# A change to a kernel

A Trainium2 kernel in raw Bass. Each change is traced through the code before it is run; then its result is given, and at the end why.

## The inputs

From the reference program:

~~~python
D_MODEL = 1024
BATCH = 1
SEQ = 2048
DEPTH = 1
CHUNK = 64
Q_BLOCK = 128
EPS = 1e-6
N_HEADS_A = 8
N_KV_A = 2
HEAD_DIM = 64
ROT_DIM = HEAD_DIM // 4
ROPE_THETA = 500000.0
N_IDX_HEADS = 8
IDX_DIM = 32
IDX_ROT_DIM = IDX_DIM // 4
TOPK_MAX = 256
WIDTH_A = N_HEADS_A * HEAD_DIM
POOL_WINDOWS = (2, 4, 8, 16)
N_POOL_GROUPS = 4
POOL_GROUP_DIM = 128
WIDTH_B = N_POOL_GROUPS * POOL_GROUP_DIM
N_BRANCHES = 2
SPLIT_SIZES = (
    WIDTH_A,
    N_KV_A * HEAD_DIM,
    N_KV_A * HEAD_DIM,
    N_IDX_HEADS * IDX_DIM,
    IDX_DIM,
    N_IDX_HEADS,
    WIDTH_A,
    WIDTH_B,
    WIDTH_B,
    N_BRANCHES * D_MODEL,
)
D_IN = int(sum(SPLIT_SIZES))
SPLIT_POINTS = [int(s) for s in np.cumsum(SPLIT_SIZES)[:-1]]
N_Q_HEADS = 8
N_KV_HEADS = 2
GQ = N_Q_HEADS // N_KV_HEADS
WINDOW = 128
BLOCK = 128
ROPE_THETA_2 = 10000.0
D_A = N_Q_HEADS * HEAD_DIM
D_KV = N_KV_HEADS * HEAD_DIM
CHUNK_2 = 128
N_GROUPS = 4
D_B = D_MODEL // 2
GROUP_W = D_B // N_GROUPS
NEG = -1e30
def setup_inputs(seed=0):
    out = dict(first_inputs(seed))
    for name, value in second_inputs(seed + 1).items():
        if name != "x":
            out[name + "_2"] = value
    return out
def setup_inputs(seed=0):
    import zlib
    import numpy as np
    out = dict(_drawn_inputs(seed))
    spreads = {}
    factors = {'norm_g': 5.422,
     'merge_bias': 8.0,
     'q_norm_g': 8.0,
     'k_norm_g': 8.0,
     'g_post_2': 33.744,
     'sinks_2': 200.0,
     'ln_v_g_2': 64.0,
     'ln_v_b_2': 200.0,
     'b_ada_2': 8.0,
     'g_pre_2': 8.0,
     'b_s_2': 33.89,
     'w_proj_a_2': 6.49}
    for name, (base, spread) in spreads.items():
        noise = np.random.default_rng([zlib.crc32(name.encode()), seed]).standard_normal(out[name].shape)
        drawn = base * np.exp(spread * noise) if base else spread * noise
        out[name] = __import__('jax').numpy.asarray(drawn.astype(out[name].dtype))
    for name, factor in factors.items():
        out[name] = (out[name] * factor).astype(out[name].dtype)
    return out
~~~

## The kernel

This version passes the check below. Parts that the changes do not touch are left out, as marked.

~~~python
from contextlib import ExitStack
import numpy as np
import concourse.bass as bass
from concourse import mybir
ALU = mybir.AluOpType
ACT = mybir.ActivationFunctionType
F32 = mybir.dt.float32
F32R = mybir.dt.float32r
BF16 = mybir.dt.bfloat16
F16 = mybir.dt.float16
I32 = mybir.dt.int32
U32 = mybir.dt.uint32
AX = mybir.AxisListType.X
DS = bass.ds
P = 128
SEQ = 2048
D = 1024
T = SEQ // P
KD = D // P
BANK = 512
GROUPS = SEQ // BANK
HD = 64
NH = 8
NKV = 2
REP = NH // NKV
# ... lines 26 to 31 left out
LOWEST = -3.0e38
# ... lines 33 to 35 left out
THIRD = 356
# ... lines 37 to 47 left out
    def __init__(self, eng, sem, base=0):
        self.eng, self.sem, self.base, self.n = eng, sem, base, 0
# ... lines 50 to 55 left out
def spread(ap, dim, n):
    a = ap.unsqueeze(dim)
    shape = list(a.shape)
    shape[dim] = n
    return a.to_broadcast(shape)
class Ctx:
    pass
def phase_constants(c, stack):
    nc = c.nc
    sb, ps, sem = c.alloc(stack, "c0")
# ... lines 66 to 71 left out
    loaded, zeroed, dve_chain = sem("loaded"), sem("zeroed"), sem("dve")
    ang_ready, tables = sem("angr"), sem("tables")
    NLOADS = 10
    with nc.Block() as block:
# ... lines 76 to 78 left out
                def load(out, src):
                    sp.dma_start(out, src).then_inc(loaded, 16)
# ... lines 81 to 91 left out
        def _(pool):
            nc.gpsimd.memset(c.ident[:], 0.0).then_inc(zeroed, 1)
# ... lines 94 to 112 left out
        def _(dve):
            step = Counter(dve, dve_chain)
            dve.wait_ge(loaded, 16 * NLOADS)
# ... lines 116 to 135 left out
            nc.vector.tensor_scalar(mirrored[:], mirrored[:], float(np.float32(np.pi / 2)), None,
                                    ALU.add).then_inc(ang_ready, 1)
# ... lines 138 to 142 left out
def modulation(c, sb, ps, sem):
# ... lines 144 to 153 left out
    col = ps("col", [P, BANK])
# ... lines 155 to 157 left out
    def load_rows(sp):
        with nc.allow_non_contiguous_dma(reason="a few KB of parameters"):
# ... lines 160 to 162 left out
            sp.dma_start(gate_b[:], c.b_ada_2[0:1, 2 * D:3 * D].to_broadcast([P, D])).then_inc(c_loaded, 16)
            sp.dma_start(g_post[:], c.g_post_2.to_broadcast([P, D])).then_inc(c_loaded, 16)
# ... lines 165 to 190 left out
        step = Counter(dve, ada_chain)
# ... lines 192 to 221 left out
def phase_tokens(c, stack, second):
    SCALE, H, PROJECT, HEADS, PACK, TURN = range(6)
    nc = c.nc
    sb, ps, sem = c.alloc(stack, "t2" if second else "t1")
# ... lines 226 to 228 left out
    if second:
        pieces = [(0, 0, 768), (VB2, 768, 512)]
# ... lines 231 to 233 left out
    else:
        pieces = [(0, 0, 3 * THIRD)]
# ... lines 236 to 254 left out
    qT = sb("qT_slot", [P, 2, NH, P], F32R)
# ... lines 256 to 291 left out
    SEED = 2
    STORES = 3 if second else 4
    def done(eng, name, t):
# ... lines 295 to 311 left out
    with nc.Block() as block:
        @block.sync
        def _(sp):
            if second:
                with nc.allow_non_contiguous_dma(reason="parameters"):
                    sp.dma_start(bs_row[:].rearrange("p g t -> p (g t)"),
                                 c.b_s_2.rearrange("o g t -> o (g t)").to_broadcast([P, 4 * P])).then_inc(setup, 16)
                    sp.dma_start(ws[:], c.w_s_2[0].rearrange("g t s -> t g s")).then_inc(setup, 16)
            def load_x(t, slot, used):
                row, before = t * P, t + 1 + SEED - 2
                sp.wait_ge(s["xs_done"], before)
                sp.wait_ge(s["ss_done"], before)
# ... lines 324 to 349 left out
            def store_turned(t, slot, used):
                tile, row, now = t, t * P, t + 1 + SEED
                sp.wait_ge(s["out_act_a"], now)
                sp.dma_start(c.qT[DS(tile, 1)].rearrange("o p n -> (o p) n"),
                             f32(qT[:, slot]).rearrange("p h t -> p (h t)")).then_inc(out_stored[slot], 16)
# ... lines 355 to 368 left out
            for slot in (0, 1):
                sp.wait_ge(h_stored[slot], 16 * T // 2)
                sp.wait_ge(v_stored[slot], 16 * T // 2)
                sp.wait_ge(out_stored[slot], 16 * STORES * T // 2)
# ... lines 373 to 430 left out
        def _(act):
# ... lines 432 to 434 left out
            def split_weights():
                for k in range(KD):
                    act.wait_ge(w_loaded[k % 2], 16 * len(pieces) * (k // 2 + 1))
# ... lines 438 to 463 left out
            def head_squares(t, slot, used):
# ... lines 465 to 470 left out
                else:
                    reuse(act, "ssh_done", t, 1)
                    nc.scalar.activation(sq[:], pj[:, slot, 0:QK * HD].rearrange("p (h w) -> p h w", h=QK), ACT.Square,
                                         scale=HD ** -0.5
# ... lines 475 to 497 left out
            def turned_q(t, slot, used):
# ... lines 499 to 501 left out
                nc.scalar.activation(qT[:, slot], pk_ps[:, 0:NH, :], ACT.Copy).then_inc(s["out_act_a"], 1)
# ... lines 503 to 512 left out
        def _(dve):
# ... lines 514 to 539 left out
            def sums(t, slot, used):
                done(dve, "sq_done", t)
                nc.vector.tensor_reduce(ss_head[:], sq[:], AX, ALU.add).then_inc(s["ssh_done"], 1)
            def heads(t, slot, used):
# ... lines 544 to 547 left out
                if second:
# ... lines 549 to 552 left out
                    nc.vector.tensor_scalar(gv[:], gelu, mean[:, slot, 0:1], None, ALU.add).then_inc(s["mean_done"], 1)
# ... lines 554 to 579 left out
            def spatial(t, slot, used):
# ... lines 581 to 584 left out
                nc.vector.tensor_tensor(gv[:], gv[:], c.lnv[:, 1, :], ALU.add).then_inc(s["vn_done"], 1)
# ... lines 586 to 601 left out
            def turned_k(t, slot, used):
# ... lines 603 to 605 left out
                nc.vector.tensor_copy(kT[:, slot], pk_ps[:, NH:NH + 2 * NKV, :]).then_inc(s["out_dve_a"], 1)
# ... lines 607 to 620 left out
        def _(pe):
# ... lines 622 to 633 left out
            def products(t, slot, some):
                for w0, p0, n in some:
                    for k in range(KD):
                        if isinstance(t, int) and t == 0 and w0 == 0:
                            pe.wait_ge(w_lo_done[k % 2], k // 2 + 1)
                        hi, lo = hT[:, slot, 0, k, :], hT[:, slot, 1, k, :]
# ... lines 640 to 663 left out
            def turn_rest(t, slot, used):
                done(pe, "out_act_a", t)
                done(pe, "out_dve_a", t)
                if second:
                    for g in range(4):
                        hi, lo = vn[:, 0, g * P:(g + 1) * P], vn[:, 1, g * P:(g + 1) * P]
# ... lines 670 to 686 left out
KEYS = 1024
def phase_first(c, stack):
    nc = c.nc
    sb, ps, sem = c.alloc(stack, "p1")
# ... lines 691 to 693 left out
    PLACES = [(p, 0) for p in range(LEAD)] + [(p, 1) for p in range(LEAD)] + \
        [(p, g) for p in range(LEAD, CHUNKS - LEAD) for g in range(UNITS)] + \
        [(p, 0) for p in range(CHUNKS - LEAD, CHUNKS)] + [(p, 1) for p in range(CHUNKS - LEAD, CHUNKS)]
    N_HALF = len(PLACES)
# ... lines 698 to 701 left out
    def unit_of(n):
        half, at = divmod(n, N_HALF)
        place, g = PLACES[at]
# ... lines 705 to 714 left out
    TILES = [list(a) + list(b) for a, b in BATCHES]
    REGION = [sum((i + 1) * P for i in TILES[0][:b]) for b in range(NB)]
    HEADS = [[(b, i, k0, min(KEYS, (i + 1) * P - k0), h) for b, i in enumerate(tiles) for k0 in range(0, (i + 1) * P, KEYS)
              for h in range(IH)] for tiles in TILES]
    N_HEADS = len(HEADS[0])
    IDX_UNITS = [(0, 21), (57, 77)]
    TRY_UNITS = [(21, 57), (77, 107)]
# ... lines 722 to 724 left out
        return min(x for x, head in enumerate(HEADS[half]) if head[0] == b)
    def ends_tile(half, x):
        return x + 1 == N_HEADS or HEADS[half][x + 1][0] != HEADS[half][x][0]
    def slices(half, x):
        lo, hi = IDX_UNITS[half]
        return max(0, (hi - lo) * KD * (x + 1 - FROM[half]) // (N_HEADS - FROM[half]))
    def beside_head(half, x, lag):
        lo, hi = IDX_UNITS[half]
        return [n for n in range(lo, hi) if slices(half, x - lag - 1) < (n - lo + 1) * KD <= slices(half, x - lag)]
    def beside_try(half, j):
        lo, hi = TRY_UNITS[half]
# ... lines 736 to 750 left out
    mask = sb("mask", [P, SEQ], BF16)
# ... lines 752 to 782 left out
    with nc.Block() as block:
        @block.sync
        def _(sp):
            def load_w(m):
# ... lines 787 to 789 left out
                col = (GA1 if kind == "g" else ZA1) + k * P
# ... lines 791 to 812 left out
            def store_mask(half, b):
                i = TILES[half][b]
                sp.wait_ge(mask_ready, half * NB + b + 1)
                sp.dma_start(c.mask[i * P:(i + 1) * P, 0:(i + 1) * P], mask[:, 0:(i + 1) * P]).then_inc(mask_stored, 16)
            def unit(n):
# ... lines 818 to 835 left out
            sp.dma_start(c.mask[0:P, 0:P], edge[:, P:2 * P]).then_inc(edge_stored, 16)
            sp.dma_start(c.mask[P:2 * P, 0:2 * P], edge[:]).then_inc(edge_stored, 16)
# ... lines 838 to 878 left out
        def _(act):
# ... lines 880 to 884 left out
            def unit(n):
# ... lines 886 to 898 left out
            def head(half, x):
# ... lines 900 to 905 left out
            def count(half, j):
                act.wait_ge(cand_ready, half * TRIES + j + 1)
                unread = relu[:].rearrange("p s n -> p (s n)").bitcast(mybir.dt.int8)
                for b in range(NACT):
                    w, o = (TILES[half][b] + 1) * P, REGION[b]
                    last = nc.scalar.activation(unread[:, o:o + w], isc[:, o:o + w], ACT.Sign, scale=-1.0,
                                                bias=level[:, b:b + 1], accum_out=counts[:, b:b + 1])
                last.then_inc(counted, 1)
            def sides(half, b):
# ... lines 915 to 919 left out
                nc.scalar.activation(side[:, e % 2, 0:w], isc[:, o:o + w], ACT.Sign, scale=-1.0, bias=level[:, b:b + 1],
                                     accum_out=balance[:, b:b + 1]).then_inc(signed, 1)
# ... lines 922 to 940 left out
            for b in range(NB):
                sides(1, b)
                if b < N_UNITS - TRY_UNITS[1][1]:
                    unit(TRY_UNITS[1][1] + b)
        @block.vector
        def _(dve):
# ... lines 947 to 950 left out
            def unit(n):
# ... lines 952 to 957 left out
            def head(half, x):
                b, i, k0, n, h = HEADS[half][x]
                e = half * N_HEADS + x
                o = REGION[b] + k0
# ... lines 962 to 965 left out
                else:
                    dve.wait_ge(summed, e)
                    nc.vector.scalar_tensor_tensor(out=acc, in0=r, scalar=w, in1=acc, op0=ALU.mult, op1=ALU.add
                                                   ).then_inc(summed, 1)
                if ends_tile(half, x):
                    dve.wait_ge(summed, e + 1)
                    nc.vector.memset(isc[0:CHUNK, o + n - CHUNK:o + n], LOWEST)
            def count(half, b, op):
                w, o = (TILES[half][b] + 1) * P, REGION[b]
                unread, at = [(ranks, 0), (keep, 0), (keep, 2 * BANK + BANK), (ranks, 0), (ranks, 4 * BANK), (keep, 0), (keep, 4 * BANK)][b]
                return nc.vector.tensor_scalar(unread[:].bitcast(mybir.dt.uint8)[:, at:at + w], isc[:, o:o + w],
                                               level[:, b:b + 1], None, op, ALU.add, accum_out=counts[:, b:b + 1])
            def begin(half, step):
# ... lines 979 to 984 left out
            def attempt(half, j, step):
# ... lines 986 to 990 left out
                if j == 0:
                    step(nc.vector.tensor_scalar(turned_bits[:], enough[:], -1.0, None, ALU.add))
# ... lines 993 to 1000 left out
            def settle(half, step):
                nc.vector.memset(upd[:], 1)
                step(nc.vector.memset(wanted[:], float(TOPK)))
                step(nc.vector.tensor_tensor(cand[:], prefix[:], upd[:], ALU.add))
# ... lines 1005 to 1009 left out
                step(nc.vector.tensor_tensor(prefix[:, 0:NACT], prefix[:, 0:NACT], upd[:, 0:NACT], ALU.add))
                step(nc.vector.tensor_tensor(level[:].bitcast(I32), prefix[:], turned_bits[:], ALU.bitwise_xor))
                nc.vector.sem_inc(fixed, 1)
            def make_mask(half, b, step):
# ... lines 1014 to 1018 left out
                nc.vector.tensor_scalar(spare[:, b:b + 1], balance[:, b:b + 1], 0.5, float(TOPK - n / 2), ALU.mult, ALU.add)
                step(nc.vector.tensor_scalar(keep[:, 0:n], s, 0.0, None, ALU.is_equal))
                step(nc.vector.tensor_tensor_scan(ranks[:, 0:n], c.ones[:, 0:1].to_broadcast([P, n]), keep[:, 0:n], 0.0,
                                                  ALU.mult, ALU.add))
                step(nc.vector.scalar_tensor_tensor(out=room[:, b:b + 1], in0=ranks[:, n - 1:n], scalar=0.5,
                                                    in1=spare[:, b:b + 1], op0=ALU.mult, op1=ALU.add))
# ... lines 1025 to 1029 left out
                nc.vector.tensor_scalar(mask[:, 0:n], keep[:, 0:n], 1.0, NEG, ALU.is_lt, ALU.mult).then_inc(mask_ready, 1)
            search, finish = Counter(dve, chain_s), Counter(dve, chain_f)
            for half in range(2):
                for x in range(N_HEADS):
# ... lines 1034 to 1036 left out
                    head(half, x)
                    if half == 0 and x - 2 in SPLIT_AT:
                        low_part(SPLIT_AT.index(x - 2))
                    for n in beside_head(half, x, 2):
                        unit(n)
                for n in beside_head(half, N_HEADS, 2) + beside_head(half, N_HEADS + 1, 2):
                    unit(n)
                begin(half, search)
                for j in range(TRIES):
                    attempt(half, j, search)
                    for n in beside_try(half, j):
                        unit(n)
# ... lines 1049 to 1052 left out
        def _(pe):
            def products(n, k):
                half, place, g, _, _ = unit_of(n)
                m = half * CHUNKS + place
# ... lines 1057 to 1061 left out
                if place == 0:
                    pe.wait_ge(h_loaded[g][k], 16 * (half + 1))
                hi, lo = hT[:, 0, k, g * BANK:(g + 1) * BANK], hT[:, 1, k, g * BANK:(g + 1) * BANK]
                wh, wl = w_hi[:, m % SLOTS_W, k, :], w_lo[:, m % SLOTS_W, k, :]
                nc.tensor.matmul(pr[n % NPR][:], wh, hi, start=(k == 0), stop=False)
                nc.tensor.matmul(pr[n % NPR][:], wh, lo, start=False, stop=False)
# ... lines 1068 to 1070 left out
            def head(half, x):
                b, _, k0, n, h = HEADS[half][x]
                e, q = half * N_HEADS + x, half * NB + b
                if e == 0:
                    pe.wait_ge(ki_loaded, 16)
                if k0 == 0 and h == 0:
                    pe.wait_ge(qi_loaded[q % 2], 16 * (q // 2 + 1))
                if e >= 2:
                    pe.wait_ge(relued, e - 1)
                for j in range(0, n, BANK):
                    w = min(BANK, n - j)
                    last = nc.tensor.matmul(sc_ps[e % 2][:, j:j + w], qiT[:, q % 2, h, :], kiT[:, k0 + j:k0 + j + w],
                                            start=True, stop=True)
                last.then_inc(scored, 1)
            for half in range(2):
                for x in range(N_HEADS):
                    head(half, x)
                    for q in range(slices(half, x - 1), slices(half, x)):
                        products(IDX_UNITS[half][0] + q // KD, q % KD)
                for n in range(*TRY_UNITS[half]):
                    for k in range(KD):
                        products(n, k)
            for n in range(TRY_UNITS[1][1], N_UNITS):
                for k in range(KD):
                    products(n, k)
def phase_attention(c, stack):
    nc = c.nc
# ... lines 1098 to 1113 stand in the diff
    s_ps = [ps(f"s_ps{n}", [P, BANK]) for n in range(NS)]
# ... lines 1115 to 1121 stand in the diff
    stored = [sem("st_even"), sem("st_odd")]
    SCALE = HD ** -0.5
    TURNS = [(i, g) for i in range(T) for g in range(NKV)]
    N_TURNS = len(TURNS)
    def pieces(i):
        n = (i + 1) * P
        return [(k0, min(BANK, n - k0)) for k0 in range(0, n, BANK)]
    KEYS = [sum(i + 1 for i, _ in TURNS[:turn]) for turn in range(N_TURNS + 1)]
    PIECES = [sum(REP * len(pieces(i)) for i, _ in TURNS[:turn]) for turn in range(N_TURNS + 1)]
    TILES = [(turn, j) for turn, (i, _) in enumerate(TURNS) for j in range(i + 1)]
    N_TILES = len(TILES)
# ... lines 1133 to 1138 stand in the diff
        inverts_at = [[] for _ in range(N_TILES + 1)]
# ... lines 1140 to 1159 stand in the diff
        return list(range(m - size + 1, m + 1)) if m >= 0 and m % size == size - 1 else []
    def ended_at(n):
        return [TILES[m][0] for m in weighed_at(n) if TILES[m][1] == TURNS[TILES[m][0]][0]]
    STEPS = N_TILES + LAG + 1
    with nc.Block() as block:
# ... lines 1165 to 1173 stand in the diff
                i, g = TURNS[turn]
                if turn >= 2:
                    sp.wait_ge(gated, turn - 1)
# ... lines 1177 to 1182 stand in the diff
                sp.dma_start(v[:, 4 * n:4 * n + 4].rearrange("p t g w -> p t (g w)"),
# ... lines 1184 to 1196 stand in the diff
                if turn + 2 < N_TURNS:
                    load_z(turn + 2)
            for s in (0, 1):
                sp.wait_ge(stored[s], 16 * T)
        @block.gpsimd
# ... lines 1202 to 1212 stand in the diff
        @block.vector
        def _(dve):
            def scores(turn, r, m):
                i, g = TURNS[turn]
# ... lines 1217 to 1248 stand in the diff
                dve.wait_ge(z_loaded[s], 16 * (turn // 2 + 1))
                if turn >= 2:
                    dve.wait_ge(stored[s], 16 * (turn // 2))
                nc.vector.tensor_tensor(aT[:, s].rearrange("p c t -> p (c t)"), o_ps[s][:], z[:, s].rearrange("p c t -> p (c t)"),
                                        ALU.mult).then_inc(gated, 1)
            for n in range(STEPS + 1):
                if n < N_TILES:
                    for turn, r, m in SCORES_AT[n]:
                        scores(turn, r, m)
                    for turn, r in INVERTS_AT[n]:
                        invert(turn, r)
                if n:
                    for turn in ended_at(n - 1):
                        finish(turn)
        @block.scalar
        def _(act):
# ... lines 1265 to 1276 stand in the diff
                    act.wait_ge(weighed, n - NPT + 1)
                nc.scalar.activation(pt[:, n % NPT], t_ps[n % NT][:], ACT.Copy).then_inc(copied, 1)
            for n in range(N_TILES):
                for turn, r in EXPS_AT[n]:
                    exponential(turn, r)
                copy_keys(n)
        @block.tensor
        def _(pe):
            def scores(turn, r, m):
                i, g = TURNS[turn]
# ... lines 1287 to 1310 stand in the diff
                i, g = TURNS[turn]
                pe.wait_ge(copied, n + 1)
                if j == 0 and g == 0 and i % 4 == 0:
                    pe.wait_ge(v_loaded, 16 * (i // 4 + 1))
                if j == 0 and turn >= 2:
                    pe.wait_ge(gated, turn - 1)
                for half, p in ((0, slice(0, HD)), (1, slice(HD, P))):
                    last = nc.tensor.matmul(o_ps[turn % 2][p], v[:, j, g, :], pt[:, n % NPT, half::2, :],
                                            start=(j == 0), stop=(j == i))
                last.then_inc(weighed, 1)
            for n in range(STEPS):
                if n < N_TILES:
                    for turn, r, m in SCORES_AT[n]:
                        scores(turn, r, m)
                    turn_keys(n)
                for m in weighed_at(n):
                    weigh(m)
def phase_pool(c, stack):
    nc = c.nc
    sb, ps, sem = c.alloc(stack, "pl")
    G = len(WINDOWS)
    u = sb("u", [P, 2, HALO + SEQ], F32)
    z = sb("z", [P, 2, SEQ], F32)
    run = sb("run", [P, 2, HALO + SEQ], F32)
    pooled = sb("pooled", [P, 2, SEQ], F32)
    p_hi = sb("p_hi", [P, 2, SEQ], F32R)
    p_lo = sb("p_lo", [P, 2, SEQ], F32R)
# ... lines 1338 to 1340 left out
    out = sb("out", [P, 2, SEQ], F32)
    m_ps = ps("m_ps", [P, SEQ])
    N_ADA, ada_rows, ada_load, ada_sigmoid, ada_silu, ada_product, ada_combine = modulation(c, sb, ps, sem)
    u_loaded, z_loaded, w_loaded = [sem("u_even"), sem("u_odd")], [sem("z_even"), sem("z_odd")], sem("w_loaded")
# ... lines 1345 to 1348 left out
    with nc.Block() as block:
        @block.sync
        def _(sp):
            sp.dma_start(w_raw[:], c.pool_w[0].rearrange("g c d -> c g d")).then_inc(w_loaded, 16)
            ada_rows(sp)
            for g in range(G):
# ... lines 1355 to 1358 left out
                sp.dma_start(z[:, s], c.zuT[8 + g]).then_inc(z_loaded[s], 16)
# ... lines 1360 to 1388 left out
        def _(dve):
            step = Counter(dve, chain)
            def pool_group(g):
# ... lines 1392 to 1394 left out
                while span < w:
                    lo = 2 * span - 1
                    dst = run[:, n % 2]
                    step(nc.vector.tensor_tensor(dst[:, lo:], src[:, lo:], src[:, lo - span:HALO + SEQ - span], ALU.add))
# ... lines 1399 to 1406 left out
            def finish(g):
                s = g % 2
                dve.wait_ge(mapped, g + 1)
                dve.wait_ge(z_loaded[s], 16 * (g // 2 + 1))
# ... lines 1411 to 1423 left out
        def _(pe):
            pe.wait_ge(w_lo_done, 1)
            for g in range(G):
# ... lines 1427 to 1431 left out
                for j in range(GROUPS):
# ... lines 1433 to 1439 left out
def load_split_weights(nc, names, raw, part, sources, to_hi, to_lo):
    loaded, hi_done, lo_dve, lo_pool = names
    def sync(sp, pieces):
        for n in pieces:
            if n >= 2:
                sp.wait_ge(lo_dve if n % 2 == 0 else lo_pool, n // 2)
            for dst, src in zip(part(n % 2), sources(n)):
                sp.dma_start(dst, src).then_inc(loaded[n % 2], 16)
    def scalar(act, pieces):
        for n in pieces:
            act.wait_ge(loaded[n % 2], 16 * len(sources(n)) * (n // 2 + 1))
            nc.scalar.activation(to_hi(n), raw[:, n % 2], ACT.Copy).then_inc(hi_done, 1)
    def vector(dve, pieces):
        for n in pieces:
# ... lines 1454 to 1456 left out
    def gpsimd(pool, pieces):
        for n in pieces:
# ... lines 1459 to 1468 left out
    sb, _, _ = c.alloc(stack, "o2" if second else "o1")
# ... lines 1470 to 1476 left out
    sb, ps, sem = c.alloc(stack, "m2" if second else "m1")
# ... lines 1478 to 1576 left out
def output_product(c, stack, second, yT):
    nc = c.nc
    sb, ps, sem = c.alloc(stack, "f2" if second else "f1")
# ... lines 1580 to 1598 left out
    with nc.Block() as block:
        @block.sync
        def _(sp):
# ... lines 1602 to 1609 left out
            sp.wait_ge(out_done, T)
            sp.dma_start(out_dram[(T - 1) * P:, :], x_out[:, (T - 1) % 2]).then_inc(stored[(T - 1) % 2], 16)
            for s in (0, 1):
                sp.wait_ge(stored[s], 16 * T // 2)
# ... lines 1614 to 1616 left out
        def _(pool):
# ... lines 1618 to 1622 left out
            for t in range(T):
                if t + 1 < T:
                    low(t + 1)
                if second:
                    s = t % 2
                    pool.wait_ge(squared, t + 1)
                    nc.gpsimd.tensor_tensor(stat[:, s, 1:2], stat[:, s, 0:1], c.eps[:, 0:1], ALU.add).then_inc(meaned, 1)
# ... lines 1630 to 1632 left out
        def _(act):
# ... lines 1634 to 1639 left out
            for t in range(T):
                if t + 1 < T:
                    high(t + 1)
                if second:
# ... lines 1644 to 1647 left out
                    nc.scalar.activation(x_out[:, t % 2], o_ps[t % 2][:], ACT.Square, scale=D ** -0.5,
                                         accum_out=stat[:, t % 2, 0:1]).then_inc(squared, 1)
        @block.vector
        def _(dve):
            vector(dve, range(KD))
            for t in range(T):
# ... lines 1654 to 1658 left out
                if second:
# ... lines 1660 to 1663 left out
                    nc.vector.tensor_tensor(x_out[:, s], x_out[:, s], x_in[:, s], ALU.add).then_inc(out_done, 1)
                else:
                    nc.vector.tensor_tensor(x_out[:, s], o_ps[s][:], x_in[:, s], ALU.add).then_inc(out_done, 1)
# ... lines 1667 to 1682 left out
def phase_second(c, stack):
    nc = c.nc
    sb, ps, sem = c.alloc(stack, "p2")
# ... lines 1686 to 1688 left out
    COLUMN = {"z": ZA2, "u": UB2, "b": ZB2, "g": GA2}
    LEAD = 3
    PLACES = [(p, 0) for p in range(LEAD)] + [(p, 1) for p in range(LEAD)] + \
        [(p, g) for p in range(LEAD, CHUNKS - LEAD) for g in range(UNITS)] + \
        [(p, 0) for p in range(CHUNKS - LEAD, CHUNKS)] + [(p, 1) for p in range(CHUNKS - LEAD, CHUNKS)]
    N_HALF = len(PLACES)
    N_UNITS = 2 * N_HALF
    SLOTS_W, NPR, NO = 3, 3, 4
    def unit_of(n):
        half, at = divmod(n, N_HALF)
        place, g = PLACES[at]
# ... lines 1700 to 1706 left out
        return sum(unit_of(u)[3] in kinds for u in range(n))
# ... lines 1708 to 1710 left out
    WIN = 2 * P
    TURNS = [(i, g) for i in range(T) for g in range(NKV)]
    N = len(TURNS)
    HALF_TURNS = N // 2
    SCALE = HD ** -0.5
    NT = 2
# ... lines 1717 to 1719 left out
        return sum(len(key_tiles(i)) for i, _ in TURNS[:turn])
    def turn_at(n, first):
        half, at = divmod(n, N_HALF)
        r, rest = divmod(at - first, 3)
        return half * HALF_TURNS + r if rest == 0 and 0 <= r < HALF_TURNS else None
    SCORES_AT, KEYS_AT, WEIGH_AT = 6, 9, 10
# ... lines 1726 to 1732 left out
    qT = sb("qT", [P, 2, NH, P], F32R)
    kT = sb("kT", [P, 2, 2 * NKV, WIN], F32R)
    v = sb("v", [P, 2, 2, 2, NKV, P], F32R)
    prob = sb("prob", [P, 2, REP, WIN], F32)
    top = sb("top", [P, 2, REP], F32)
    peak = sb("peak", [P, 2, REP], F32)
    minus = sb("minus", [P, 2, REP], F32)
    sink_d = sb("sink_d", [P, 2, REP], F32)
    sink_e = sb("sink_e", [P, 2, REP], F32)
    total = sb("total", [P, 2, REP], F32)
    inv = sb("inv", [P, 2, REP], F32)
# ... lines 1744 to 1747 left out
    s_ps = ps("s_ps", [P, REP, WIN])
    t_ps = [ps(f"t_ps{n}", [P, REP, P]) for n in range(2)]
# ... lines 1750 to 1757 left out
    tile_loaded, z_loaded = [sem("tile_even"), sem("tile_odd")], [sem("zl_even"), sem("zl_odd")]
    a_stored = [sem("as_even"), sem("as_odd")]
    scored, read, peaked, negated, exped = sem("scored"), sem("read"), sem("peaked"), sem("negated"), sem("exped")
    summed, inv_done, normed = sem("summed"), sem("inv_done"), sem("normed")
    turned, hi_done, lo_done, weighed, gated = sem("turned"), sem("hi_done"), sem("lo_done"), sem("weighed"), sem("gated")
# ... lines 1763 to 1769 left out
    with nc.Block() as block:
        @block.sync
        def _(sp):
            def load_w(m):
# ... lines 1774 to 1776 left out
                col = COLUMN[kind] + k * P
# ... lines 1778 to 1786 left out
            def load_tile(i):
                s, lo = i % 2, 0 if i else 1
                if i >= 2:
                    sp.wait_ge(weighed, keys_before(2 * (i - 1)))
                sp.dma_start(f32(qT[:, s]).rearrange("p h t -> p (h t)"), c.qT[i]).then_inc(tile_loaded[s], 16)
                sp.dma_start(f32(kT[:, s, :, lo * P:]), c.kT[:, :, (i - 1 + lo) * P:(i + 1) * P].rearrange("j p t -> p j t")
                             ).then_inc(tile_loaded[s], 16)
                sp.dma_start(f32(v[:, s, lo:]).rearrange("p t j g w -> p t (j g w)"),
                             c.v[i - 1 + lo:i + 1].rearrange("t p n -> p t n")).then_inc(tile_loaded[s], 16)
            def load_z(turn):
# ... lines 1797 to 1803 left out
                sp.dma_start(z[:, turn % 2], c.zuT[2 * g:2 * g + 2, :, i * P:(i + 1) * P].rearrange("c p t -> p c t")
                             ).then_inc(z_loaded[turn % 2], 16)
# ... lines 1806 to 1869 left out
            for s in (0, 1):
                sp.wait_ge(a_stored[s], 16 * T)
        @block.gpsimd
        def _(pool):
# ... lines 1874 to 1877 left out
            def normalise(turn):
                s, lo = turn % 2, 0 if TURNS[turn][0] else P
                pool.wait_ge(inv_done, turn + 1)
                nc.gpsimd.tensor_tensor(prob[:, s, :, lo:], prob[:, s, :, lo:], spread(inv[:, s], 2, WIN - lo), ALU.mult
                                        ).then_inc(normed, 1)
# ... lines 1883 to 1889 left out
        def _(act):
# ... lines 1891 to 1895 left out
            def unit(n):
# ... lines 1897 to 1907 left out
            def exponentials(turn):
                s, lo = turn % 2, 0 if TURNS[turn][0] else P
                act.wait_ge(negated, turn + 1)
                for r in range(REP):
                    nc.scalar.activation(prob[:, s, r, lo:], prob[:, s, r, lo:], ACT.Exp, bias=minus[:, s, r:r + 1], scale=SCALE,
                                         accum_out=total[:, s, r:r + 1])
                nc.scalar.activation(sink_e[:, s], sink_d[:, s], ACT.Exp).then_inc(exped, 1)
            def high_parts(turn):
                for j in range(len(key_tiles(TURNS[turn][0]))):
                    n = keys_before(turn) + j
                    act.wait_ge(turned, n + 1)
                    if n >= NT:
                        act.wait_ge(weighed, n - NT + 1)
# ... lines 1921 to 1933 left out
        def _(dve):
            def scores(turn):
                i, g = TURNS[turn]
                s, lo = turn % 2, 0 if i else P
                dve.wait_ge(scored, turn + 1)
                if turn >= 2:
                    dve.wait_ge(turned, keys_before(turn - 1))
                for r in range(REP):
                    last = nc.vector.tensor_tensor_reduce(out=prob[:, s, r, lo:], in0=s_ps[:, r, lo:], in1=c.bandmask[:, lo:],
                                                          scale=1.0, scalar=LOWEST, op0=ALU.add, op1=ALU.max,
                                                          accum_out=top[:, s, r:r + 1])
                last.then_inc(read, 1)
                dve.wait_ge(read, turn + 1)
# ... lines 1947 to 1951 left out
                nc.vector.tensor_scalar(minus[:, s], peak[:, s], -1.0, None, ALU.mult).then_inc(negated, 1)
            def invert(turn):
                s = turn % 2
                dve.wait_ge(exped, turn + 1)
                nc.vector.tensor_tensor(total[:, s], total[:, s], sink_e[:, s], ALU.add).then_inc(summed, 1)
                dve.wait_ge(summed, turn + 1)
                nc.vector.reciprocal(inv[:, s], total[:, s]).then_inc(inv_done, 1)
# ... lines 1959 to 1964 left out
            def finish(turn):
                s = turn % 2
                dve.wait_ge(weighed, keys_before(turn + 1))
                dve.wait_ge(z_loaded[s], 16 * (turn // 2 + 1))
# ... lines 1969 to 1973 left out
            def unit(n):
# ... lines 1975 to 2001 left out
        def _(pe):
            def products(n):
                half, place, g, _, _ = unit_of(n)
# ... lines 2005 to 2009 left out
                for k in range(KD):
                    if place == 0:
                        pe.wait_ge(h_loaded[g][k], 16 * (half + 1))
                    hi, lo = hT[:, 0, k, g * BANK:(g + 1) * BANK], hT[:, 1, k, g * BANK:(g + 1) * BANK]
# ... lines 2014 to 2018 left out
            def scores(turn):
                i, g = TURNS[turn]
                s, lo = i % 2, 0 if i else P
                if g == 0:
                    pe.wait_ge(tile_loaded[s], 48 * (i // 2 + 1))
                if turn:
                    pe.wait_ge(read, turn)
# ... lines 2026 to 2030 left out
            def turn_keys(turn):
                i, g = TURNS[turn]
                pe.wait_ge(normed, turn + 1)
                for j, kt in enumerate(key_tiles(i)):
# ... lines 2035 to 2037 left out
                    for r in range(REP):
                        col = (kt - i + 1) * P
                        last = nc.tensor.transpose(t_ps[n % 2][:, r, :], prob[:, turn % 2, r, col:col + P], c.ident[:])
                    last.then_inc(turned, 1)
            def weigh(turn):
# ... lines 2043 to 2046 left out
                for j, kt in enumerate(tiles):
                    n = keys_before(turn) + j
                    pe.wait_ge(lo_done, n + 1)
                    at = kt - i + 1
# ... lines 2051 to 2053 left out
                    nc.tensor.matmul(o_ps[:], vl, pt[:, n % NT, 0], start=False, stop=(j == len(tiles) - 1)).then_inc(weighed, 1)
# ... lines 2055 to 2066 left out
def build_program(nc, ins, out):
# ... lines 2068 to 2073 left out
        def sb(name, shape, dt):
            return stack.enter_context(nc.sbuf_tensor(f"{prefix}_{name}", shape, dt))
        def ps(name, shape):
            return stack.enter_context(nc.psum_tensor(f"{prefix}_{name}", shape, F32))
        def sem(name):
            return nc.alloc_semaphore(f"{prefix}_{name}")
# ... lines 2080 to 2082 left out
    def dram(name, shape):
        return nc.dram_tensor(name, shape, F32, kind=kind).ap()
    c.hT = dram("s_hT", [2, KD, P, SEQ])
    c.qT = dram("s_qT", [T, P, NH * P])
# ... lines 2087 to 2093 left out
    c.mask = nc.dram_tensor("s_mask", [SEQ, SEQ], BF16, kind=kind).ap()
# ... lines 2095 to 2100 left out
        sb, _, _ = alloc(keep, "keep")
        c.ident = sb("ident", [P, P], F32)
# ... lines 2103 to 2136 left out
def kernel(**inputs):
# ... lines 2138 to 2141 left out
    for name in INPUTS:
        a = np.ascontiguousarray(inputs[name])
        arrays[f"in_{name}"] = a
        ins.append(nc.dram_tensor(f"in_{name}", a.shape, mybir.dt.from_np(a.dtype), kind="ExternalInput").ap())
# ... lines 2146 to 2149 left out
~~~

## The check

Each version is built for the chip and then run in the instruction-level simulator with its race detector on. The run must end, and the outputs must be finite and agree with the reference within bounds. A version can fail by a data race, a semaphore race, a deadlock, NaN or inf, wrong values, a read of memory that it has not written, or a refusal by the build. The simulator fills memory that was never written with NaN and refuses most reads of bytes that still belong to an earlier tile. The race detector takes semaphore waits and drains, with what follows from them, as order. Queue order serves between TensorE's matmuls and transposes, except in the row-tile case below; on another engine it does not order a compute instruction's write after an earlier compute instruction's read, whatever the distance. It also counts as data races, when nothing orders them, two engines on one PSUM bank and 32-partition quadrant, reads included; two matmuls from different row tiles of one tiling mode into one bank and quadrant; and two Pool instructions in which different Q7 cores both read or both write the same 16 partitions, the cores being counted from each operand's start partition. A wait on an engine's compute instruction covers its earlier compute instructions. Most reads of SBUF or PSUM bytes last written under another tensor's name are refused, padding included.

## Change 1, to the kernel above

~~~diff
--- before.py
+++ after.py
@@ -1098,16 +1098,19 @@
     sb, ps, sem = c.alloc(stack, "a1")
     PAIRS = REP // 2
     NS, NT, NPT, NPROB = 3, 3, 8, 3
-    qT = sb("qT", [P, 2, NH, P], F32R)
+    STATS = 64
+    BATCHED = 8
+    NQ = 3
+    qT = sb("qT", [P, NQ, NH, P], F32R)
     kT = sb("kT", [P, 2 * NKV, SEQ], F32R)
     v = sb("v", [P, T, NKV, HD], F32)
-    mask = sb("mask", [P, 2, SEQ], BF16)
+    mask = sb("mask", [P, NQ, SEQ], BF16)
     prob = sb("prob", [P, NPROB * REP, SEQ], F32)
-    tops = sb("tops", [P, NPROB * REP, GROUPS], F32)
-    top = sb("top", [P, NPROB * REP], F32)
-    minus = sb("minus", [P, NPROB * REP], F32)
-    total = sb("total", [P, NPROB * REP], F32)
-    inv = sb("inv", [P, NPROB * REP], F32)
+    tops = sb("tops", [P, STATS, GROUPS], F32)
+    top = sb("top", [P, STATS], F32)
+    minus = sb("minus", [P, STATS], F32)
+    total = sb("total", [P, STATS], F32)
+    inv = sb("inv", [P, STATS], F32)
     pt = sb("pt", [P, NPT, REP, P], F32)
     z = sb("z", [P, 2, PAIRS, P], F32)
     aT = sb("aT", [P, 2, PAIRS, P], F32)
@@ -1115,7 +1118,7 @@
     t_ps = [ps(f"t_ps{n}", [P, REP, P]) for n in range(NT)]
     o_ps = [ps(f"o_ps{n}", [P, PAIRS * P]) for n in range(2)]
     k_loaded, v_loaded = sem("k_loaded"), sem("v_loaded")
-    q_loaded, z_loaded = [sem("q_even"), sem("q_odd")], [sem("z_even"), sem("z_odd")]
+    q_loaded, z_loaded = [sem(f"q_loaded{n}") for n in range(NQ)], [sem("z_even"), sem("z_odd")]
     scored, read, maxed, negated, exped = sem("scored"), sem("read"), sem("maxed"), sem("negated"), sem("exped")
     turned, copied, weighed = sem("turned"), sem("copied"), sem("weighed")
     inv_done, normed, gated = sem("inv_done"), sem("normed"), sem("gated")
@@ -1133,6 +1136,25 @@
     AHEAD = 8
     LAG = 2
     PAIRED = 12
+    def packed():
+        out, b, col = [], 0, 0
+        for i, _ in TURNS:
+            n = (i + 1) * P
+            if col + n > SEQ:
+                b, col = b + 1, 0
+            out.append((b, col))
+            col += n
+        return out
+    BINS = packed()
+    FIRST = sum(b == 0 for b, _ in BINS)
+    def freed(turn):
+        b = BINS[turn][0] - NPROB
+        return KEYS[max(t for t in range(N_TURNS) if BINS[t][0] == b) + 1] if b >= 0 else 0
+    def place(turn, r):
+        b, col = BINS[turn]
+        return (b % NPROB) * REP + r, col
+    def negations(turn, r):
+        return turn + 1 if turn < BATCHED else BATCHED + (turn - BATCHED) * REP + r + 1
     def feeding():
         scores_at = [[] for _ in range(N_TILES + 1)]
         exps_at = [[] for _ in range(N_TILES + 1)]
@@ -1140,20 +1162,22 @@
         done = 0
         for turn, (i, _) in enumerate(TURNS):
             items = [(r, m) for r in range(REP) for m in range(len(pieces(i)))]
-            begin = KEYS[max(turn - NPROB + 1, 0)] + 1 if turn >= NPROB else 0
-            begin = max(begin, done)
+            begin = max(freed(turn) + 1 if freed(turn) else 0, done)
             end = max(KEYS[turn] - AHEAD, begin + 1)
             for x, (r, m) in enumerate(items):
                 step = begin + (end - begin) * x // len(items)
-                if turn < 2:
-                    step = 0
+                if turn < FIRST:
+                    step = max(KEYS[turn] - 4, 0)
                 scores_at[step].append((turn, r, m))
                 done = step
-                if m == len(pieces(i)) - 1:
-                    exps_at[min(step + 1, KEYS[turn]) if turn >= 2 else 0].append((turn, r))
-                    inverts_at[min(step + 2, KEYS[turn]) if turn >= 2 else 0].append((turn, r))
+                if m < len(pieces(i)) - 1 or (turn < BATCHED and r < REP - 1):
+                    continue
+                for q in range(REP) if turn < BATCHED else [r]:
+                    exps_at[max(KEYS[turn] - 2, 0) if turn < FIRST else min(step + 1, KEYS[turn])].append((turn, q))
+                inverts_at[max(KEYS[turn] - 1, 0) if turn < FIRST else min(step + 2, KEYS[turn])].append((turn, r))
         return scores_at, exps_at, inverts_at
     SCORES_AT, EXPS_AT, INVERTS_AT = feeding()
+    SCORED_FROM = [min(n for n in range(N_TILES + 1) if any(TURNS[turn][0] == i for turn, _, _ in SCORES_AT[n])) for i in range(T)]
     def weighed_at(n):
         m = n - LAG
         size = 2 if m < PAIRED else 4
@@ -1165,9 +1189,9 @@
         @block.sync
         def _(sp):
             def load(i):
-                s = i % 2
-                if i >= 2:
-                    sp.wait_ge(read, PIECES[2 * (i - 1)])
+                s = i % NQ
+                if i >= NQ:
+                    sp.wait_ge(read, PIECES[2 * (i - NQ + 1)])
                 sp.dma_start(f32(qT[:, s]).rearrange("p h t -> p (h t)"), c.qT[i]).then_inc(q_loaded[s], 16)
                 sp.dma_start(mask[:, s, 0:(i + 1) * P], c.mask[i * P:(i + 1) * P, 0:(i + 1) * P]).then_inc(q_loaded[s], 16)
             def load_z(turn):
@@ -1177,6 +1201,7 @@
                 sp.dma_start(z[:, turn % 2], c.zuT[2 * g:2 * g + 2, :, i * P:(i + 1) * P].rearrange("c p t -> p c t")
                              ).then_inc(z_loaded[turn % 2], 16)
             load(0)
+            loaded = NQ
             for n in range(4):
                 sp.dma_start(f32(kT[:, :, n * BANK:(n + 1) * BANK]),
                              c.kT[:, :, n * BANK:(n + 1) * BANK].rearrange("j p t -> p j t")).then_inc(k_loaded, 16)
@@ -1184,13 +1209,15 @@
                              c.v1[4 * n:4 * n + 4].rearrange("t p n -> p t n")).then_inc(v_loaded, 16)
                 if n == 0:
                     load(1)
+                    load(2)
                     load_z(0)
                     load_z(1)
                 sp.wait_ge(k_loaded, 16 * (n + 1))
                 sp.wait_ge(v_loaded, 16 * (n + 1))
             for turn, (i, g) in enumerate(TURNS):
-                if g == 0 and i + 2 < T:
-                    load(i + 2)
+                while loaded < T and SCORED_FROM[loaded] <= KEYS[turn + 1] + LAG + 8:
+                    load(loaded)
+                    loaded += 1
                 sp.wait_ge(gated, turn + 1)
                 sp.dma_start(c.aT[2 * g:2 * g + 2, :, i * P:(i + 1) * P].rearrange("c p t -> p c t"), aT[:, turn % 2]
                              ).then_inc(stored[turn % 2], 16)
@@ -1202,11 +1229,14 @@
         def _(pool):
             def normalise(turn, r):
                 n = (TURNS[turn][0] + 1) * P
-                head = turn * REP + r
-                slot = head % (NPROB * REP)
-                pool.wait_ge(inv_done, head + 1)
-                nc.gpsimd.tensor_scalar(prob[:, slot, 0:n], prob[:, slot, 0:n], inv[:, slot:slot + 1], None, ALU.mult
-                                        ).then_inc(normed, 1)
+                pool.wait_ge(inv_done, negations(turn, r))
+                if turn < BATCHED:
+                    (at, col), st = place(turn, 0), (turn * REP) % STATS
+                    p, f = prob[:, at:at + REP, col:col + n], spread(inv[:, st:st + REP], 2, n)
+                else:
+                    (at, col), st = place(turn, r), (turn * REP + r) % STATS
+                    p, f = prob[:, at, col:col + n], inv[:, st:st + 1].to_broadcast([P, n])
+                nc.gpsimd.tensor_tensor(p, p, f, ALU.mult).then_inc(normed, 1)
             for n in range(N_TILES + 1):
                 for turn, r in INVERTS_AT[n]:
                     normalise(turn, r)
@@ -1217,32 +1247,37 @@
                 k0, n = pieces(i)[m]
                 unit = PIECES[turn] + r * len(pieces(i)) + m
                 head = turn * REP + r
-                slot = head % (NPROB * REP)
+                st, (at, col) = head % STATS, place(turn, r)
                 if g == 0 and r == 0 and m == 0:
-                    dve.wait_ge(q_loaded[i % 2], 32 * (i // 2 + 1))
-                if turn >= NPROB and r == 0 and m == 0:
-                    dve.wait_ge(turned, KEYS[turn - NPROB + 1])
+                    dve.wait_ge(q_loaded[i % NQ], 32 * (i // NQ + 1))
+                if freed(turn) and r == 0 and m == 0:
+                    dve.wait_ge(turned, freed(turn))
                 dve.wait_ge(scored, unit + 1)
-                nc.vector.tensor_tensor_reduce(out=prob[:, slot, k0:k0 + n], in0=s_ps[unit % NS][:, 0:n],
-                                               in1=mask[:, i % 2, k0:k0 + n], scale=1.0, scalar=LOWEST, op0=ALU.add,
-                                               op1=ALU.max, accum_out=tops[:, slot, m:m + 1]).then_inc(read, 1)
+                nc.vector.tensor_tensor_reduce(out=prob[:, at, col + k0:col + k0 + n], in0=s_ps[unit % NS][:, 0:n],
+                                               in1=mask[:, i % NQ, k0:k0 + n], scale=1.0, scalar=LOWEST, op0=ALU.add,
+                                               op1=ALU.max, accum_out=tops[:, st, m:m + 1]).then_inc(read, 1)
+                if turn < BATCHED:
+                    if r == REP - 1:
+                        dve.wait_ge(read, unit + 1)
+                        nc.vector.tensor_scalar(minus[:, st - r:st + 1], tops[:, st - r:st + 1, 0], -SCALE, None, ALU.mult
+                                                ).then_inc(negated, 1)
+                    return
                 if m < len(pieces(i)) - 1:
                     return
                 dve.wait_ge(read, unit + 1)
-                if m:
-                    nc.vector.tensor_reduce(top[:, slot:slot + 1], tops[:, slot, 0:m + 1], AX, ALU.max).then_inc(maxed, 1)
-                else:
-                    nc.vector.tensor_copy(top[:, slot:slot + 1], tops[:, slot, 0:1]).then_inc(maxed, 1)
-                dve.wait_ge(maxed, head + 1)
-                nc.vector.tensor_scalar(minus[:, slot:slot + 1], top[:, slot:slot + 1], -SCALE, None, ALU.mult
+                nc.vector.tensor_reduce(top[:, st:st + 1], tops[:, st, 0:m + 1], AX, ALU.max).then_inc(maxed, 1)
+                dve.wait_ge(maxed, head + 1 - BATCHED * REP)
+                nc.vector.tensor_scalar(minus[:, st:st + 1], top[:, st:st + 1], -SCALE, None, ALU.mult
                                         ).then_inc(negated, 1)
             def invert(turn, r):
                 head = turn * REP + r
-                slot = head % (NPROB * REP)
+                st = head % STATS
                 dve.wait_ge(exped, head + 1)
-                if head >= NPROB * REP:
-                    dve.wait_ge(normed, head - NPROB * REP + 1)
-                nc.vector.reciprocal(inv[:, slot:slot + 1], total[:, slot:slot + 1]).then_inc(inv_done, 1)
+                if head >= STATS:
+                    before, q = divmod(head - STATS, REP)
+                    dve.wait_ge(normed, negations(before, q))
+                lo = st - r if turn < BATCHED else st
+                nc.vector.reciprocal(inv[:, lo:st + 1], total[:, lo:st + 1]).then_inc(inv_done, 1)
             def finish(turn):
                 s = turn % 2
                 dve.wait_ge(weighed, KEYS[turn + 1])
@@ -1265,12 +1300,14 @@
             def exponential(turn, r):
                 n = (TURNS[turn][0] + 1) * P
                 head = turn * REP + r
-                slot = head % (NPROB * REP)
-                act.wait_ge(negated, head + 1)
-                if turn >= NPROB:
-                    act.wait_ge(inv_done, head - NPROB * REP + 1)
-                nc.scalar.activation(prob[:, slot, 0:n], prob[:, slot, 0:n], ACT.Exp, bias=minus[:, slot:slot + 1],
-                                     scale=SCALE, accum_out=total[:, slot:slot + 1]).then_inc(exped, 1)
+                st, (at, col) = head % STATS, place(turn, r)
+                act.wait_ge(negated, negations(turn, r))
+                if head >= STATS:
+                    before, q = divmod(head - STATS, REP)
+                    act.wait_ge(inv_done, negations(before, q))
+                p = prob[:, at, col:col + n]
+                nc.scalar.activation(p, p, ACT.Exp, bias=minus[:, st:st + 1], scale=SCALE, accum_out=total[:, st:st + 1]
+                                     ).then_inc(exped, 1)
             def copy_keys(n):
                 act.wait_ge(turned, n + 1)
                 if n >= NPT:
@@ -1287,24 +1324,24 @@
                 k0, n = pieces(i)[m]
                 unit = PIECES[turn] + r * len(pieces(i)) + m
                 if g == 0 and r == 0 and m == 0:
-                    pe.wait_ge(q_loaded[i % 2], 32 * (i // 2 + 1))
+                    pe.wait_ge(q_loaded[i % NQ], 32 * (i // NQ + 1))
                     if i % 4 == 0:
                         pe.wait_ge(k_loaded, 16 * (i // 4 + 1))
                 if unit >= NS:
                     pe.wait_ge(read, unit - NS + 1)
                 for part in (0, 1):
-                    last = nc.tensor.matmul(s_ps[unit % NS][:, 0:n], qT[:, i % 2, g * REP + r, :],
+                    last = nc.tensor.matmul(s_ps[unit % NS][:, 0:n], qT[:, i % NQ, g * REP + r, :],
                                             kT[:, 2 * g + part, k0:k0 + n], start=(part == 0), stop=(part == 1))
                 last.then_inc(scored, 1)
             def turn_keys(n):
                 turn, j = TILES[n]
                 if j == 0:
-                    pe.wait_ge(normed, REP * (turn + 1))
+                    pe.wait_ge(normed, negations(turn, REP - 1))
                 if n >= NT:
                     pe.wait_ge(copied, n - NT + 1)
                 for r in range(REP):
-                    last = nc.tensor.transpose(t_ps[n % NT][:, r, :],
-                                               prob[:, (turn * REP + r) % (NPROB * REP), j * P:(j + 1) * P], c.ident[:])
+                    at, col = place(turn, r)
+                    last = nc.tensor.transpose(t_ps[n % NT][:, r, :], prob[:, at, col + j * P:col + (j + 1) * P], c.ident[:])
                 last.then_inc(turned, 1)
             def weigh(n):
                 turn, j = TILES[n]
~~~

### Trace

1. The hunks in order.
   - Buffers: `qT` and `mask` go from 2 to NQ = 3 slots. `tops`, `top`, `minus`, `total`, `inv` go from 12 to STATS = 64 rows. `prob` keeps 12 rows.
   - Semaphores: `q_loaded` becomes three.
   - Helpers: `packed`, `BINS`, `FIRST`, `freed`, `place`, `negations`.
   - `feeding()`: new steps for scores, exponentials and inversions; `SCORED_FROM` is added.
   - Sync: `load` uses slot `i % NQ`, three early loads, then a `while` on `SCORED_FROM`.
   - Pool: `normalise` becomes a `tensor_tensor`, one per turn below BATCHED = 8, else one per head, waiting on `inv_done` and incrementing `normed`.
   - Vector: `scores` uses packed places and `invert` the STATS rows, with one `negated` and one `inv_done` per batched turn.
   - Scalar: `exponential` waits on `negations`.
   - Tensor: `turn_keys` waits `normed >= negations(turn, REP - 1)` and reads through `place`.

2. Base numbers. `TURNS` has 32 entries. KEYS[0..10] = 0, 1, 2, 4, 6, 9, 12, 16, 20, 25, 30. N_TILES = 272.

3. Packing. Widths are 128, 128, 256, 256, 384, 384, 512, 512, 640, ...
   - Running columns for turns 0 to 6 end at 128, 256, 512, 768, 1152, 1536, 2048. The last is not above SEQ, so turn 6 sits in bin 0 at columns 1536 to 2047.
   - Turn 7 opens bin 1, followed by turns 8 and 9 (ending at 1792). Bin 2 holds 10 and 11, bin 3 holds 12 and 13, bin 4 holds 14 and 15. From turn 16 on each turn has its own bin.
   - So FIRST = 7. The last bin is 20, rows (20 % 3)*4 = 8 to 11, inside 12. No access leaves `prob`.

4. Does a reused bin get overwritten before its transposes? Turn 12 (b = 3) has `freed` = KEYS[7] = 16, the end of turn 6. Turn 16 has KEYS[12] = 42. Turn 31 (b = 20) reuses bin 17, whose only turn is 28, so KEYS[29]. `dve.wait_ge(turned, freed(turn))` covers every reader of the bin; closed.

5. Loads. `load(0)`, `load(1)`, `load(2)` fill three slots.
   - `load(3)` waits `read >= PIECES[2]` = 8, all of i = 0, whose slot 0 it takes. `load(4)` waits 16, `load(5)` waits 24.
   - SCORED_FROM[3] and SCORED_FROM[4] are both 8, against KEYS[1] + 10 = 11, so both are issued at turn 0. The scores they wait for sit at step 0.
   - `q_loaded[i % NQ]` at 32*(i//NQ + 1) matches two DMAs per load. Closed for these trips.

6. Feeding, first turns. For turn < 7:
   - scores at max(KEYS-4, 0): 0, 0, 0, 0, 2, 5, 8.
   - exponentials at max(KEYS-2, 0): 0, 0, 0, 2, 4, 7, 10.
   - inversions at max(KEYS-1, 0): 0, 0, 1, 3, 5, 8, 11.

   Turn 6 is therefore scored at 8, exponentiated at 10 and inverted at 11.

7. Feeding, turn 7. It is not below FIRST, though it is below BATCHED. `freed` is 0 and `done` is 8, so begin = 8 and end = max(16 - 8, 9) = 9. Each step is 8 + x//4 = 8 for x = 0..3. Exponentials go to min(9, 16) = 9 and the inversion to min(10, 16) = 10. Turn 7 comes before turn 6 in both lists.

8. Turn 8: begin = 8, end = max(12, 9) = 12, eight items at 8, 8, 9, 9, 10, 10, 11, 11. Head (8,0) is exponentiated at 9 and inverted at 10; (8,1) at 10 and 11. So INVERTS_AT[10] = (7,3), (8,0) and INVERTS_AT[11] = (6,3), (8,1).

9. All counters assume turn order. Does this break `exped`? ACT at n = 9 runs turn 7 and (8,0), taking `exped` from 24 to 29; at n = 10 turn 6 and (8,1) take it to 34. `invert(7, 3)` waits 32 and `invert(8, 0)` waits 33. Both are reached only after all of turn 7 and (8,0) are finished, so the data read are right. `negated` keeps score order: step 8 scores 6, 7, then (8,0). Closed.

10. Is there a deadlock from DVE at n = 10 waiting for ACT at n = 10? ACT needs `copy_keys(9)`, hence `turn_keys(9)`, which is turn 5, j = 0, waiting `normed >= 6`. Turn 5 is inverted at step 8. The chain moves.

11. `inv_done` and Pool order. After turns 0 to 5, `inv_done` is 6. DVE at n = 10 adds turn 7 (7) and (8,0) (8). Pool walks the same list: `normalise(7, 3)` waits `negations(7, 3)` = 8 and goes; `normed` becomes 7. Then `normalise(8, 0)` waits 9, given by `invert(6, 3)` at n = 11; `normed` becomes 8. Only then comes `normalise(6, 3)`, giving `normed` = 9.

12. The reader of turn 6. Tile 12 is (turn 6, j = 0). The code is `pe.wait_ge(normed, negations(turn, REP - 1))` with value 7. Which increment meets 7? By step 11 it is turn 7's, not turn 6's. Turn 6's in-place multiply is the ninth increment.

13. Does another wait order them? In `turn_keys(12)` `copied >= 10` comes from ACT, with no Pool completion for turn 6 behind it. PE's `read` waits come from DVE. By DVE's n = 12 only `invert(6)` is known to have run, not Pool's multiply. No wait on `normed` for reuse of `inv` is reached this early, since `head >= STATS` needs turn 16. Tile 13 has j = 1 and waits on nothing from Pool. Turn 7's own wait at tile 16, `normed >= 8`, is also met before turn 6's increment.

14. So `nc.gpsimd.tensor_tensor(p, p, f, ALU.mult)` writes rows 0 to 3, columns 1536 to 2047 of `prob`, while PE's `transpose` reads columns 1536 to 1663 of the same rows, with nothing ordering the pair. The Trainium skill's architecture overview says engines run in parallel and synchronise only through semaphores, so an unsynchronised pair on one memory is a hazard.

15. Remaining places. The Pool operands are SBUF only, and the spread `inv` is an ordinary zero-step input. `inv` rows lo to st are written by `invert` before `inv_done`. For batched turns `total` rows are written by four activations before `exped` reaches head + 1. `maxed` starts at head 32, matching `head + 1 - BATCHED * REP`. SBUF grows by about 8 KiB for `qT` and `mask` and under 2 KiB for the statistics; the full total cannot be formed, as the kept tensors are left out.

16. Weighing. The out-of-order pair (7 before 6) follows from fixed arithmetic at build time, so the missing order exists on every schedule. Values might also be wrong, but the race detector meets the unordered read and write first. The forecast is a data race on `prob` between the Pool multiply of turn 6 and the transposes of tiles 12 onward.

Verdict before the run: it fails with a data race (chance of passing: 6 in 100).

### Result

The version failed with a data race.

~~~text
RaceCondition: Single-core race (core 0)
READ(a1_prob) without proper synchronization with prior op WRITE(a1_prob) which is Pool instruction #273, but this READ is only synchronized with Pool instructions through #271.
Prior Instruction I-9547 :  PL TensorTensor wait:S[a1_inv_done]>=7 out=[dt.float32@a1_prob_set+1536:[[24576, 128], [2048, 4], [1, 512]]] in=[dt.float32@a1_prob_set+1536:[[24576, 128], [2048, 4], [1, 512]], dt.float32@a1_inv_set+24:[[64, 128], [1, 4], [0, 512]]] op=AluOpType.mult  update:S[a1_normed]++1
Current Instruction I-12579 :  PE Matmult wait:S[a1_copied]>=10 out=[dt.float32@a1_t_ps0_set:[[512, 128], [1, 128]]] in=[dt.float32@keep_ident_set:[[128, 128], [1, 128]], dt.float32@a1_prob_set+1536:[[24576, 128], [1, 128]]] start_tensor_calc=True stop_tensor_calc=True is_transpose=True tile_size=(128, 128) tile_position=(0, 0) 
~~~

## Trying a fix

Steps 7, 11 and 12 found it. The prior write, Pool #273 (`a1_inv_done` >= 7, `inv` row 24), is turn 6's; PE's synchronisation through #271 reaches turn 7's. Turn 6 must precede turn 7 in both `exps_at` and `inverts_at`; mending the two placements keeps every counter.

~~~diff
--- before.py
+++ after.py
@@ -1174,6 +1174,6 @@
                     continue
                 for q in range(REP) if turn < BATCHED else [r]:
-                    exps_at[max(KEYS[turn] - 2, 0) if turn < FIRST else min(step + 1, KEYS[turn])].append((turn, q))
-                inverts_at[max(KEYS[turn] - 1, 0) if turn < FIRST else min(step + 2, KEYS[turn])].append((turn, r))
+                    exps_at[min(step + 1, KEYS[turn])].append((turn, q))
+                inverts_at[min(step + 2, KEYS[turn])].append((turn, r))
         return scores_at, exps_at, inverts_at
     SCORES_AT, EXPS_AT, INVERTS_AT = feeding()
~~~

Score steps and `KEYS` never decrease, so both minima follow turn order. Turns 6 and 7 now share step 9 for exponentials and 10 for inversions, with 6 first. `normed` >= 7 then includes turn 6. Turn 1 moves to step 1, still before tile 1's transpose. No space or count changes. The remaining risk is a later fault, in bin reuse or loads, that the early stop hid. Chance of passing: 86 in 100.

The patched version passed the check.

The run passed: the build, the race detector and the values now accept turn order across turns 6 and 7; the patched version was not run on a chip. The patch cures the fault by reordering the work and adds no wait. It gives up the change's separate placement of exponentials and inversions for turns 1 to 6; for turns 3 to 6 both move one step earlier. No run tested either line alone.

## Why change 1 failed

The rule comes from the code: `normed` and `inv_done` are bare counts, so `negations(turn, r)` names the right increment only if heads are inverted in turn order. The earlier kernel placed inversions at 0 for turns 0 and 1 and used the `min` form from turn 2, which kept that order. On a chip the transposes may read unnormalised or half-written probabilities (not run).

The trace in hindsight. The forecast before the first run was right. Steps 6 to 8 gave the inversion order, step 11 the order of the increments, and step 12 decided the case; they hold. One clause of step 15 is false for turn 6: its `total` rows are not written before `exped` reaches head + 1 = 28, because turn 7's four activations at n = 9 take the count from 24 to 28 and turn 6's are increments 30 to 33. `invert(6, 3)` still reads finished rows, since DVE has already waited for 33 in `invert(8, 0)`. Step 13's claim that nothing else orders the pair is borne out by the race report. The patched version settles step 10's deadlock doubt and the packing, slot and load doubts of steps 3 to 5 only for the repaired order, in the simulator. Step 15 left the SBUF total open because the kept tensors are left out; the build accepted it.

To carry over. When a schedule uses one placement formula for early items and another for later ones, list the issue order across the boundary and check that no wait computed from an item's index can pass before the work of that item has been completed.
